# A change to a kernel

A Trainium2 kernel in raw Bass. Each change is traced through the code before it is run; then its result is given, and at the end why.

## The inputs

From the reference program:

~~~python
D_MODEL = 1024
BATCH = 1
SEQ = 2048
DEPTH = 1
DEC_BATCH = 8
DEC_SEQ = 4
PAST_LEN = 2048
PAGE_SIZE = 128
D_MIX = 1024
N_HEADS = 8
NOPE_DIM = 64
ROPE_DIM = 32
V_DIM = 64
Q_RANK = 256
KV_RANK = 128
ATT_W = N_HEADS * V_DIM
POOL_WINDOWS = (2, 4, 8, 16)
POOL_GROUPS = len(POOL_WINDOWS)
POOL_W = 256
POOL_GW = POOL_W // POOL_GROUPS
POOL_HIST = max(POOL_WINDOWS) - 1
CONV_W = D_MIX - ATT_W - POOL_W
CONV_K = 31
CONV_HIST = CONV_K - 1
IN_COLS = Q_RANK + KV_RANK + ROPE_DIM + POOL_W + 2 * CONV_W + D_MIX
SPLIT_AT = (Q_RANK,
            Q_RANK + KV_RANK,
            Q_RANK + KV_RANK + ROPE_DIM,
            Q_RANK + KV_RANK + ROPE_DIM + POOL_W,
            Q_RANK + KV_RANK + ROPE_DIM + POOL_W + 2 * CONV_W)
ATT_SCALE = (NOPE_DIM + ROPE_DIM) ** -0.5
ROPE_THETA = 10000.0
Q_BLOCK = 128
EPS = 1e-6
kernel_name = 'hymba_mla_pool_conformer_decode_step'
_drawn_inputs = setup_inputs
def setup_inputs(seed: int = 0) -> dict:
    key = jax.random.key(seed)
    ks = jax.random.split(key, 32)
    f32 = jnp.float32
    n_pages = PAST_LEN // PAGE_SIZE
    n_used = DEC_BATCH * n_pages
    n_phys = n_used + max(1, n_used // 4)
    def nrm(k, shape, scale=1.0):
        return scale * jax.random.normal(k, shape, f32)
    def gain(k, shape):
        return 1.0 + 0.1 * jax.random.normal(k, shape, f32)
    page_table = jax.random.permutation(ks[4], n_phys)[:n_used].reshape(DEC_BATCH, n_pages).astype(jnp.int32)
    return {
        'x_prompt': nrm(ks[0], (BATCH, SEQ, D_MODEL)),
        'x_sample': nrm(ks[1], (DEC_BATCH, DEC_SEQ, D_MODEL)),
        'cache_ckv': nrm(ks[2], (DEPTH, n_phys, PAGE_SIZE, KV_RANK)),
        'cache_krope': nrm(ks[3], (DEPTH, n_phys, PAGE_SIZE, ROPE_DIM)),
        'page_table': page_table,
        'state_pool': nrm(ks[5], (DEPTH, DEC_BATCH, POOL_HIST, POOL_W)),
        'state_conv': nrm(ks[6], (DEPTH, DEC_BATCH, CONV_HIST, CONV_W), 0.5),
        'norm_pre': gain(ks[7], (DEPTH, D_MODEL)),
        'w_in': nrm(ks[8], (DEPTH, D_MODEL, IN_COLS), D_MODEL ** -0.5),
        'q_norm': gain(ks[9], (DEPTH, Q_RANK)),
        'w_uq': nrm(ks[10], (DEPTH, Q_RANK, N_HEADS * (NOPE_DIM + ROPE_DIM)), Q_RANK ** -0.5),
        'kv_norm': gain(ks[11], (DEPTH, KV_RANK)),
        'w_uk': nrm(ks[12], (DEPTH, KV_RANK, N_HEADS, NOPE_DIM), KV_RANK ** -0.5),
        'w_uv': nrm(ks[13], (DEPTH, KV_RANK, N_HEADS, V_DIM), KV_RANK ** -0.5),
        'pool_w': nrm(ks[14], (DEPTH, POOL_GROUPS, POOL_GW, POOL_GW), POOL_GW ** -0.5),
        'pool_scale': gain(ks[15], (DEPTH, POOL_W)),
        'conv_dw': nrm(ks[16], (DEPTH, CONV_K, CONV_W), CONV_K ** -0.5),
        'conv_b': nrm(ks[17], (DEPTH, CONV_W), 0.02),
        'conv_ln_g': gain(ks[18], (DEPTH, CONV_W)),
        'conv_ln_b': nrm(ks[19], (DEPTH, CONV_W), 0.02),
        'conv_pw': nrm(ks[20], (DEPTH, CONV_W, CONV_W), CONV_W ** -0.5),
        'w_out': nrm(ks[21], (DEPTH, D_MIX, D_MODEL), D_MIX ** -0.5),
        'norm_post': gain(ks[22], (DEPTH, D_MODEL)),
    }
def setup_inputs(seed=0):
    import zlib
    import numpy as np
    out = dict(_drawn_inputs(seed))
    spreads = {}
    factors = {'cache_krope': 3.063, 'q_norm': 5.24, 'conv_b': 3.694, 'conv_ln_b': 6.494}
    for name, (base, spread) in spreads.items():
        noise = np.random.default_rng([zlib.crc32(name.encode()), seed]).standard_normal(out[name].shape)
        drawn = base * np.exp(spread * noise) if base else spread * noise
        out[name] = __import__('jax').numpy.asarray(drawn.astype(out[name].dtype))
    for name, factor in factors.items():
        out[name] = (out[name] * factor).astype(out[name].dtype)
    return out
~~~

## The kernel

This version passes the check below. Parts that the changes do not touch are left out, as marked.

~~~python
from contextlib import ExitStack
import concourse.bass as bass
from concourse import mybir
from concourse.alu_op_type import AluOpType as ALU
F32 = mybir.dt.float32
F32R = mybir.dt.float32r
BF16 = mybir.dt.bfloat16
I32 = mybir.dt.int32
ACT = mybir.ActivationFunctionType
AXX = mybir.AxisListType.X
P = 128
D_MODEL, D_MIX = 1024, 1024
SEQ, DEC_BATCH, DEC_SEQ = 2048, 8, 4
SAMPLES = DEC_BATCH * DEC_SEQ
HEADS, NOPE, ROPE, VDIM = 8, 64, 32, 64
HALF = ROPE // 2
Q_RANK, KV_RANK = 256, 128
POOL_W, CONV_W = 256, 256
POOL_HIST, CONV_K = 15, 31
CONV_HIST = CONV_K - 1
ATT_W = HEADS * VDIM
PAGE, N_PAGES = 128, 16
EPS = 1e-6
GROUP = 512
TILES = GROUP // P
GROUPS = SEQ // GROUP
KC = D_MODEL // P
TOK_COLS = Q_RANK + KV_RANK + ROPE
IN1 = TOK_COLS + 2 * CONV_W + POOL_W
QC, CC = Q_RANK // P, CONV_W // P
UH = POOL_HIST + 1
PASSES = ((0, 0), (1, 0), (0, 1))
# ... lines 33 to 41 left out
class Banks:
# ... lines 43 to 45 left out
        self.done = [sem(f"{name}_done{b}") for b in range(self.n)]
        self.free = [sem(f"{name}_free{b}") for b in range(self.n)]
    def count(self, it, job):
        return it * self.per + job // self.n + 1
    def wait_free(self, eng, it, job):
        eng.wait_ge(self.free[job % self.n], self.count(it, job))
        return self.t[job % self.n]
    def wait_done(self, eng, it, job):
        eng.wait_ge(self.done[job % self.n], self.count(it, job))
        return self.t[job % self.n]
def stage1(nc, a, keep):
    ctx = ExitStack()
    with ctx:
        def sb(name, shape, dt=F32):
            return ctx.enter_context(nc.sbuf_tensor(name, shape, dt))
# ... lines 61 to 64 left out
        ident, rstd_all = keep["ident"], keep["rstd_all"]
        w_in = sb("w_in", [P, 2, KC, IN1], F32R)
# ... lines 67 to 72 left out
        conv_b, inv_w = cols[:, 16:18], cols[:, 18:20]
        dw = cols[:, 20:].rearrange("p (c k) -> p c k", c=CC)
        g_kv = sb("g_kv", [P, KV_RANK])
        half, eps = sb("half", [P, 2 * TILES]), sb("eps", [P, 2 * TILES])
        zero, inv_rank = sb("zero", [P, 1]), sb("inv_rank", [P, 2 * TILES])
# ... lines 78 to 84 left out
        with nc.sbuf_tensor("stage", [P, 2, IN1], F32) as stage, nc.Block() as block:
            @block.sync
            def _(sp):
# ... lines 88 to 95 left out
            def _(act):
# ... lines 97 to 101 left out
            def _(dve):
# ... lines 103 to 114 left out
        hT = sb("hT", [P, 2, KC, GROUP], F32R)
        xtok = sb("xtok", [P, D_MODEL])
        junk = sb("junk", [P, Q_RANK], BF16)
        ssx, rx = sb("ssx", [P, TILES]), sb("rx", [P, TILES])
        ssq, rq = sb("ssq", [P, 2 * TILES]), sb("rq", [P, 2 * TILES])
        rb = sb("rb", [P, GROUP])
        zt = sb("zt", [P, TILES, TOK_COLS])
        krd = sb("krd", [P, TILES, P])
        rope4 = sb("rope4", [P, 4, TILES, HALF])
# ... lines 124 to 126 left out
        cst = sb("cst", [P, TILES, ROPE])
        sg = sb("sg", [P, GROUP])
        krt = sg
        aT = sb("aT", [P, CC, CONV_HIST + GROUP])
# ... lines 131 to 136 left out
        st6, mv, ry = sb("st6", [P, TILES, 6]), sb("mv", [P, TILES, 2]), sb("ry", [P, TILES])
        qst, kst = sb("qst", [P, 2, GROUP]), sb("kst", [P, 2, GROUP])
        aS = sb("aS", [P, CC, DEC_BATCH, CONV_HIST + DEC_SEQ])
        uS = sb("uS", [P, CC, DEC_BATCH, UH + DEC_SEQ])
        pw, plw = sb("pw", [P, CC, CONV_W]), sb("plw", [P, CC, P])
        mm = Banks(sem, "mm", [ctx.enter_context(nc.psum_tensor(f"mm{i}", [P, GROUP], F32)) for i in range(4)], 28)
        tr = Banks(sem, "tr", [ctx.enter_context(nc.psum_tensor(f"tr{i}", [P, GROUP], F32)) for i in range(2)], 6)
        cv = Banks(sem, "cv", [ctx.enter_context(nc.psum_tensor(f"cv{i}", [P, GROUP], F32)) for i in range(2)], 6)
        s = {n: sem(n) for n in (
            "const", "split", "hT_free", "xtok_ld", "xtok_free", "rx", "rx_free", "rb", "u_ld",
            "sgate", "sig", "aval", "glu", "a_free", "upool", "u_free", "conv", "z", "zt_free", "ckv_out",
            "ssq", "rq", "nrm", "kr", "krd_free", "kr_out", "hi", "pair", "krt", "krt_out", "cs_ld", "cst_ld", "cs_free",
            "qst", "kst", "d", "pool", "mv", "ry", "yn", "act", "prep", "tail_out", "rmid", "stats", "x_hi", "rstd", "vmid")}
        xt_ld = [sem(f"xt_ld{i}") for i in range(4)]
# ... lines 151 to 161 stand in the diff
                self.n, self.tiles, self.rows = (SAMPLES, 1, SAMPLES) if smp else (GROUP, TILES, P)
            def wait(self, eng, name, per, n):
                eng.wait_ge(s[name] if isinstance(name, str) else name, self.it * per + n)
            def bl(self, ap):
                return ap.rearrange("p (b l) -> p b l", l=DEC_SEQ) if self.smp else ap
        def over_groups(eng, group, tail, between=None):
            group(Group(0, False), None)
            with eng.Fori(1, GROUPS) as it:
# ... lines 170 to 172 left out
            group(Group(GROUPS, True), Group(GROUPS - 1, False))
            tail(Group(GROUPS, True))
        with nc.Block() as block:
            @block.sync
            def _(sp):
# ... lines 178 to 180 left out
                sp.dma_start(aS[:, :, :, 0:CONV_HIST], a["state_conv"]).then_inc(s["const"], 16)
                sp.dma_start(uS[:, :, :, 1:UH], a["state_pool"]).then_inc(s["const"], 16)
                def store_rest(G, uses):
                    rows = bass.ds(SEQ if G.smp else G.it * GROUP, G.n)
                    for n in uses:
                        G.wait(sp, "kst", KST, n + 1)
                        src = kst[:, n % 2, 0:G.n]
                        if n < 4:
                            dst = a["KT"][n * P:(n + 1) * P, rows]
                        elif n < 8:
                            if G.smp:
                                src = kst[0:SAMPLES, n % 2, :]
                                dst = a["V"][SEQ + (n - 4) * SAMPLES:SEQ + (n - 3) * SAMPLES, :]
                            else:
                                src = kst[:, n % 2, :]
                                dst = a["V"][bass.ds(G.it * GROUP + (n - 4) * P, P), :]
                        else:
                            dst = a["Y"][ATT_W + (n - 8) * P:ATT_W + (n - 7) * P, rows]
                        sp.dma_start(dst, src).then_inc(k_out[n % 2], 16)
                def tail(G):
                    store_rest(G, range(10, KST))
                def group(G, before):
                    it = G.it
                    first = SEQ if G.smp else it * GROUP
                    rows = bass.ds(first, G.n)
                    G.wait(sp, "cs_free", 1, 1)
# ... lines 207 to 214 stand in the diff
                    if G.smp:
                        sp.dma_start(a["ckv_s"], lat[:, 0, :]).then_inc(s["ckv_out"], 16)
                        G.wait(sp, "kr", 1, 2)
                        sp.dma_start(a["krope_s"], rot[:, 0, :]).then_inc(s["kr_out"], 16)
                    else:
# ... lines 220 to 225 stand in the diff
                        G.wait(sp, "qst", HEADS, h + 1)
                        sp.dma_start(a["QT"][h * P:(h + 1) * P, rows], qst[:, h % 2, 0:G.n]).then_inc(q_out[h % 2], 16)
                    store_rest(G, range(10))
                def histories():
                    sp.wait_ge(s["u_free"], GROUPS + 1)
                    sp.dma_start(a["pool_p"].rearrange("(c p) n -> p c n", p=P), uT[:, :, 1:UH]).then_inc(s["tail_out"], 16)
                    sp.wait_ge(s["a_free"], GROUPS + 1)
                    sp.dma_start(a["conv_p"].rearrange("(c p) n -> p c n", p=P), aT[:, :, 0:CONV_HIST]).then_inc(s["tail_out"], 16)
                over_groups(sp, group, tail, histories)
                sp.dma_start(a["pool_s"], uS[:, :, :, DEC_SEQ + 1:]).then_inc(s["tail_out"], 16)
                sp.dma_start(a["conv_s"], aS[:, :, :, DEC_SEQ:]).then_inc(s["tail_out"], 16)
                sp.wait_ge(s["tail_out"], 64)
                for name in ("ckv_out", "kr_out", "krt_out"):
                    sp.wait_ge(s[name], 16 * (GROUPS + 2))
                for i in range(2):
                    sp.wait_ge(q_out[i], 16 * (HEADS // 2 * (GROUPS + 1) + 1))
                    sp.wait_ge(k_out[i], 16 * (KST // 2 * (GROUPS + 1) + 1))
            @block.gpsimd
            def _(pool):
# ... lines 245 to 250 left out
                def load_chunk(first, k):
                    pool.dma_start(xbuf(k), a["xT"][k * P:(k + 1) * P, bass.ds(first, GROUP)]).then_inc(xt_ld[k % 4], 16)
                for k in range(4):
                    load_chunk(0, k)
                pool.memset(krd[:, :, :], 0.0).then_inc(s["prep"], 1)
                pool.memset(aT[:, :, 0:CONV_HIST], 0.0).then_inc(s["prep"], 1)
# ... lines 257 to 261 left out
                def rms_x(value):
                    pool.tensor_tensor(ssx[:, :], ssx[:, :], eps[:, 0:TILES], ALU.add).then_inc(s["rmid"], 1)
                    pool.wait_ge(s["rmid"], value)
                    pool.tensor_tensor(rx[:, :], ssx[:, :], half[:, 0:TILES], ALU.pow).then_inc(s["rx"], 1)
# ... lines 266 to 268 left out
                def second_parts(g):
                    for k in range(KC):
                        pool.wait_ge(s["x_hi"], g * KC + k + 1)
                        pool.tensor_tensor(hT[:, 1, k, :], xbuf(k), f32(hT[:, 0, k, :]), ALU.subtract).then_inc(s["split"], 1)
                        if k + 4 < KC:
                            pool.wait_ge(s["split"], g * KC + k + 1)
                            load_chunk(g * GROUP, k + 4)
                def inv_std(G):
                    nt, rows = G.tiles, G.rows
                    G.wait(pool, "mv", TILES, nt)
                    pool.tensor_tensor(mv[0:rows, 0:nt, 1], mv[0:rows, 0:nt, 1], eps[0:rows, 0:nt], ALU.add).then_inc(s["vmid"], 1)
                    G.wait(pool, "vmid", 1, 1)
                    pool.tensor_tensor(ry[0:rows, 0:nt], mv[0:rows, 0:nt, 1], half[0:rows, 0:nt], ALU.pow).then_inc(s["ry"], 1)
                second_parts(0)
                pool.wait_ge(s["xtok_free"], TILES)
                rms_x(1)
                def group(G, before):
                    it, n, nt, rows = G.it, G.n, G.tiles, G.rows
                    done = [0]
                    def step(ins):
                        ins.then_inc(s["pool"], 1)
                        done[0] += 1
                        G.wait(pool, "pool", POOL_OPS, done[0])
                    if not G.smp:
# ... lines 293 to 298 stand in the diff
                        v = aS[:, c, :, CONV_HIST:] if G.smp else aT[:, c, CONV_HIST:]
                        pool.tensor_tensor(v, v, G.bl(sg[:, 0:n]), ALU.mult).then_inc(s["glu"], 1)
                        if before and c == 0:
                            inv_std(before)
                    G.wait(pool, "upool", CC, CC)
                    L = UH + (DEC_SEQ if G.smp else GROUP)
                    def cut(t, c0, c1, p0, lo, hi):
                        if not G.smp:
# ... lines 307 to 311 left out
                    def both(c0, c1, f):
                        if not G.smp:
                            return [f(c0, c1)]
                        return [f(c, c + 1) for c in range(c0, c1)]
                    def add(dst, src, c0, c1, p0, lo, w):
# ... lines 317 to 331 left out
                    if not G.smp:
                        for k in (2, 3):
                            load_chunk(it * GROUP + GROUP, k)
                    for c in range(CC):
                        if G.smp:
                            part = sA[:, :, :].rearrange("p c n -> p (c n)")[:, c * DEC_BATCH * L:(c + 1) * DEC_BATCH * L].rearrange("p (b n) -> p b n", b=DEC_BATCH)[:, :, UH:]
                            last = pool.tensor_tensor(part, part, spread(inv_w[:, c:c + 1], part), ALU.mult)
                        else:
                            step(pool.tensor_tensor(sA[:, c, UH:2 * UH], sA[:, c, UH:2 * UH],
                                                    icnt[:, bass.ds(it, 1), c, :].rearrange("p o n -> p (o n)"), ALU.mult))
                            last = pool.tensor_tensor(sA[:, c, 2 * UH:L], sA[:, c, 2 * UH:L], spread(inv_w[:, c:c + 1], sA[:, c, 2 * UH:L]), ALU.mult)
                        step(last)
                    for c in range(CC):
                        pool.tensor_tensor(cut(sA, c, c + 1, 0, UH, L), cut(sA, c, c + 1, 0, UH, L), cut(u, c, c + 1, 0, UH, L),
                                           ALU.subtract).then_inc(s["d"], 1)
# ... lines 347 to 368 stand in the diff
                        G.wait(pool, "rx_free", 1, 1)
                        rms_x(it + 2)
                    assert G.smp or done[0] == POOL_OPS, done
                over_groups(pool, group, inv_std)
            @block.scalar
            def _(act):
                def load_xtok(row):
                    act.dma_start(xtok[:, :], a["x"][bass.ds(row, P), :]).then_inc(s["xtok_ld"], 16)
                def square_x(g, j):
                    act.wait_ge(s["xtok_ld"], g * (16 * TILES) + 16 * (j + 1))
                    act.activation(xtok[:, :], xtok[:, :], ACT.Square, scale=D_MODEL ** -0.5, accum_out=ssx[:, j:j + 1]).then_inc(s["xtok_free"], 1)
                    act.wait_ge(s["xtok_free"], g * TILES + j + 1)
                    if j + 1 < TILES:
                        load_xtok(g * GROUP + (j + 1) * P)
                def first_part(g, k):
                    act.wait_ge(xt_ld[k % 4], g * (4 * KC) + 16 * (k // 4 + 1))
                    act.activation(hT[:, 0, k, :], xbuf(k), ACT.Copy).then_inc(s["x_hi"], 1)
# ... lines 386 to 391 left out
                def stage_out(G, u, banks, job, rows_=P, cols_=None, **scale):
# ... lines 393 to 395 left out
                    act.activation(kst[0:rows_, u % 2, 0:w], bank[0:rows_, 0:w], ACT.Copy, **scale).then_inc(s["kst"], 1)
                    G.wait(act, "kst", KST, u + 1)
                    act.sem_inc(banks.free[job % banks.n], 1)
                def tail(G):
                    n = G.n
                    cv.wait_done(act, G.it, YB + 1)
                    for c in range(CC):
                        bank = cv.wait_done(act, G.it, YB + c)
                        act.activation(ya[:, c, 0:n], bank[:, 0:n], ACT.Silu, scale=ln_g[:, c:c + 1], bias=ln_b[:, c:c + 1]).then_inc(s["act"], 1)
                        G.wait(act, "act", CC, c + 1)
                        act.sem_inc(cv.free[(YB + c) % cv.n], 1)
                    for c in range(CC):
                        stage_out(G, 10 + c, cv, CV + c)
                def group(G, before):
# ... lines 410 to 425 stand in the diff
                        bank = mm.wait_done(act, it, TOK0 + j)
                        act.activation(zt[0:rows, j, :], bank[0:rows, 0:TOK_COLS], ACT.Copy, scale=rx[0:rows, j:j + 1]).then_inc(s["z"], 1)
                        G.wait(act, "z", TILES, j + 1)
                        act.sem_inc(mm.free[(TOK0 + j) % mm.n], 1)
                        act.activation(junk[0:rows, 0:Q_RANK], zt[0:rows, j, 0:Q_RANK], ACT.Square,
                                       accum_out=ssq[0:rows, j:j + 1]).then_inc(s["ssq"], 1)
                        G.wait(act, "ssq", 2 * TILES, 2 * j + 1)
# ... lines 433 to 439 stand in the diff
                        act.activation(dst, bank[:, 0:n], ACT.Copy).then_inc(s["hi"], 1)
                    bank = tr.wait_done(act, it, T_KR)
                    G.wait(act, "krt_out", 16, 16)
                    act.activation(krt[NOPE:P, 0:n], bank[NOPE:P, 0:n], ACT.Copy).then_inc(s["krt"], 1)
                    G.wait(act, "krt", 1, 1)
                    act.sem_inc(tr.free[T_KR % tr.n], 1)
                    if not G.smp:
                        G.wait(act, "hT_free", 1, 1)
                        G.wait(act, "rx", 1, 1)
                        for k in range(6):
                            first_part(it + 1, k)
                            if k in (3, 5):
                                square_x(it + 1, k // 4)
                    for u in range(8):
                        if u < 4:
                            stage_out(G, u, mm, K0 + u)
                        else:
# ... lines 457 to 464 stand in the diff
            @block.vector
            def _(dve):
                dve.wait_ge(s["prep"], 5)
                dve.wait_ge(s["const"], 80)
                def stats(G):
                    rows = G.rows
# ... lines 471 to 475 left out
                    for j in range(G.tiles):
                        G.wait(dve, "yn", 2 * TILES, j + 1)
                        dve.sem_inc(s["stats"], 1)
                        dve.bn_aggr(mv[0:rows, j, :], st6[0:rows, j, :]).then_inc(s["mv"], 1)
                def normalise(G):
                    rows = G.rows
                    G.wait(dve, "ry", 1, 1)
                    for j in range(G.tiles):
                        v = cv.t[(YF + j // 2) % cv.n][0:rows, (j % 2) * CONV_W:(j % 2 + 1) * CONV_W]
                        dve.tensor_scalar(yn[0:rows, j, :], v, mv[0:rows, j, 0:1], ry[0:rows, j:j + 1], ALU.subtract, ALU.mult).then_inc(s["yn"], 1)
# ... lines 486 to 512 stand in the diff
                    for c in range(CC):
                        bank = mm.wait_done(dve, it, T0 + 2 * c)
                        if c:
                            G.wait(dve, "glu", CC, 1)
                        dve.tensor_tensor(sg[:, 0:n], bank[:, 0:n], rb[:, 0:n], ALU.mult).then_inc(s["sgate"], 1)
                        G.wait(dve, "sgate", CC, c + 1)
                        dve.sem_inc(mm.free[(T0 + 2 * c) % mm.n], 1)
                        if before and c:
                            normalise(before)
                        run(4 * c)
                        bank = mm.wait_done(dve, it, T0 + 2 * c + 1)
                        dst = aS[:, c, :, CONV_HIST:] if G.smp else aT[:, c, CONV_HIST:]
                        dve.tensor_tensor(dst, G.bl(bank[:, 0:n]), G.bl(rb[:, 0:n]), ALU.mult).then_inc(s["aval"], 1)
                        G.wait(dve, "aval", CC, c + 1)
                        dve.sem_inc(mm.free[(T0 + 2 * c + 1) % mm.n], 1)
                        if before and c == 0:
                            stats(before)
                        run(4)
                    G.wait(dve, "u_free", 1, 1)
                    for c in range(CC):
                        bank = mm.wait_done(dve, it, T0 + 4 + c)
                        dst = uS[:, c, :, UH:] if G.smp else uT[:, c, UH:]
# ... lines 535 to 549 stand in the diff
                        hi, lo = (cq[:, i, q, 0:n] if q < QC else ckv[:, i, 0:n] for i in range(2))
                        dve.tensor_tensor(lo, bank[:, 0:n], f32(hi), ALU.subtract).then_inc(s["pair"], 1)
                        G.wait(dve, "pair", 3, q + 1)
# ... lines 553 to 569 stand in the diff
                pe.wait_ge(s["const"], 80)
                def product(out, pairs):
                    for i, (w, x) in enumerate(pairs):
                        for q, (pw_, px) in enumerate(PASSES):
                            last = pe.matmul(out, w(pw_), x(px), start=(i == 0 and q == 0), stop=(i == len(pairs) - 1 and q == 2))
                    return last
                def to_tokens(G):
                    nt, rows = G.tiles, G.rows
                    G.wait(pe, "conv", CONV_OPS, CONV_OPS)
                    for q in range(2):
                        bank = cv.wait_free(pe, G.it, YF + q)
                        for j in (2 * q, 2 * q + 1):
                            for c in range(CC if j < nt else 0):
                                last = pe.transpose(bank[0:rows, (j % 2) * CONV_W + c * P:(j % 2) * CONV_W + (c + 1) * P],
                                                    y[:, c, j * P:j * P + rows], ident[:, :])
                        if 2 * q < nt:
                            last.then_inc(cv.done[(YF + q) % cv.n], 1)
                        else:
                            pe.sem_inc(cv.done[(YF + q) % cv.n], 1)
                def to_channels(G):
                    nt, rows = G.tiles, G.rows
                    G.wait(pe, "yn", 2 * TILES, 2 * nt)
                    for c in range(CC):
                        bank = cv.wait_free(pe, G.it, YB + c)
                        for j in range(nt):
                            last = pe.transpose(bank[:, j * P:j * P + rows], yn[0:rows, j, c * P:(c + 1) * P], ident[0:rows, 0:rows])
                        last.then_inc(cv.done[(YB + c) % cv.n], 1)
                def pointwise(G):
                    n = G.n
                    G.wait(pe, "act", CC, CC)
                    for c in range(CC):
                        bank = cv.wait_free(pe, G.it, CV + c)
                        for k in range(CC):
                            last = pe.matmul(bank[:, 0:n], pw[:, k, c * P:(c + 1) * P], ya[:, k, 0:n], start=(k == 0), stop=(k == CC - 1))
                        last.then_inc(cv.done[(CV + c) % cv.n], 1)
                def tail(G):
                    to_tokens(G)
                    to_channels(G)
# ... lines 608 to 644 stand in the diff
                            G.wait(pe, "kr", 1, 2)
                        bank = tr.wait_free(pe, it, T_CQ + q)
                        for j in range(nt):
                            src = zt[0:rows, j, q * P:(q + 1) * P] if q < 3 else krd[0:rows, j, :]
                            last = pe.transpose(bank[:, j * P:j * P + rows], src, ident[0:rows, 0:rows])
                        last.then_inc(tr.done[(T_CQ + q) % tr.n], 1)
                    pe.wait_ge(tr.done[T_KR % tr.n], tr.count(it, T_KR))
                    pe.sem_inc(s["zt_free"], 1)
                    pe.sem_inc(s["krd_free"], 1)
                    G.wait(pe, "pair", 3, 2)
                    for h in range(HEADS):
                        bank = mm.wait_free(pe, it, Q0 + h)
                        product(bank[:, 0:n], [(lambda i, k=k: w_uq[:, i, k, h * P:(h + 1) * P], lambda i, k=k: cq[:, i, k, 0:n])
                                               for k in range(QC)]).then_inc(mm.done[(Q0 + h) % mm.n], 1)
                    G.wait(pe, "pair", 3, 3)
                    for q in range(4):
                        bank = mm.wait_free(pe, it, K0 + q)
                        product(bank[:, 0:n], [(lambda i: w_uk[:, i, q * P:(q + 1) * P], lambda i: ckv[:, i, 0:n])]).then_inc(mm.done[(K0 + q) % mm.n], 1)
                    for j in range(4):
                        bank = mm.wait_free(pe, it, V0 + j)
                        t0 = 0 if G.smp else j * P
                        product(bank[0:rows, :], [(lambda i: ckv[:, i, t0:t0 + rows], lambda i: w_uv[:, i, :])]).then_inc(mm.done[(V0 + j) % mm.n], 1)
                    G.wait(pe, "d", CC, CC)
                    for c in range(CC):
                        bank = mm.wait_free(pe, it, PL0 + c)
# ... lines 670 to 675 left out
                        pe.matmul(out, plw[:, c, :], d, start=True, stop=True).then_inc(mm.done[(PL0 + c) % mm.n], 1)
                    tr.wait_free(pe, it, T_SPARE)
# ... lines 678 to 680 left out
def stage2(nc, a, keep):
    ctx = ExitStack()
    with ctx:
        def sb(name, shape, dt=F32):
            return ctx.enter_context(nc.sbuf_tensor(name, shape, dt))
        def sem(name):
            return ctx.enter_context(nc.semaphore("s2_" + name))
        ident, rden = keep["ident"], keep["rden"]
# ... lines 689 to 703 left out
        J = len(jobs)
        sc = Banks(sem, "sc", [ctx.enter_context(nc.psum_tensor(f"sc{i}", [P, GROUP], F32)) for i in range(5)], J)
        tr = Banks(sem, "tr", [ctx.enter_context(nc.psum_tensor(f"tp{i}", [P, GROUP], F32)) for i in range(2)], J)
# ... lines 707 to 717 left out
        for n, (_, g) in ends.items():
# ... lines 719 to 725 left out
        first = [(lambda i: q2[:, 0, i, :], qraw[:, :]), (lambda i: k2[0:NOPE, 0, i, :], kraw[0:NOPE, :]),
                 (lambda i: v2[:, 0, :, i * VDIM:(i + 1) * VDIM], vraw[:, :, :])]
        first = [(lambda i, b=b: k2[NOPE:P, b, i, :], kraw[NOPE:P, :]) for b in range(2)] + first
        with nc.Block() as block:
            @block.sync
            def _(sp):
# ... lines 732 to 763 left out
            def _(pool):
# ... lines 765 to 774 left out
                def split(b, before):
# ... lines 776 to 779 left out
                        pool.tensor_tensor(dst(1), src, f32(dst(0)), ALU.subtract).then_inc(s["split"], 1)
                    pool.wait_ge(s["split"], before + SP_N)
                pool.wait_ge(s["first_lo"], 5)
                pool.sem_inc(s["split"], SP_N)
# ... lines 784 to 789 left out
            def _(pe):
# ... lines 791 to 837 left out
            def _(act):
# ... lines 839 to 847 left out
                def hi(i, n):
                    hf, t, c, w, last = jobs[n]
                    bank = tr.wait_done(act, i, n)
                    if t % 4 == 0:
                        before = [e for e in ends if e < n]
# ... lines 853 to 877 left out
            def _(dve):
# ... lines 879 to 895 left out
                mxc, count = [], 0
# ... lines 897 to 928 left out
def stage3(nc, a, keep):
    ctx = ExitStack()
    with ctx:
        def sb(name, shape, dt=F32):
            return ctx.enter_context(nc.sbuf_tensor(name, shape, dt))
        def ps(name):
            return ctx.enter_context(nc.psum_tensor(name, [P, GROUP], F32))
        def sem(name):
            return ctx.enter_context(nc.semaphore("s3_" + name))
        ident = keep["ident"]
        B4 = 4
        PAST = N_PAGES * PAGE
        CH = PAST // GROUP
# ... lines 942 to 955 left out
        lat = sb("lat", [P, B4, N_PAGES, KV_RANK])
        kr = sb("kr", [P, B4, N_PAGES, ROPE])
# ... lines 958 to 983 left out
        with nc.Block() as block:
            @block.sync
            def _(sp):
# ... lines 987 to 1013 left out
            def _(pool):
# ... lines 1015 to 1042 left out
            def _(pe):
# ... lines 1044 to 1104 left out
            def _(act):
                act.wait_ge(s["zero"], 3)
                with act.Fori(0, 2) as i:
                    for c in range(CH + 1):
                        if c == 0:
                            act.wait_ge(s["nm"], i + 1)
                        src = sc[c][:, :] if c < CH else snew[:, :]
# ... lines 1112 to 1114 left out
            def _(dve):
# ... lines 1116 to 1179 left out
def stage4(nc, a, keep):
    ctx = ExitStack()
    with ctx:
        def sb(name, shape, dt=F32):
            return ctx.enter_context(nc.sbuf_tensor(name, shape, dt))
        def sem(name):
            return ctx.enter_context(nc.semaphore("s4_" + name))
        ident, rstd_all, rden = keep["ident"], keep["rstd_all"], keep["rden"]
# ... lines 1188 to 1193 left out
        half, eps = sb("half4", [P, 1]), sb("eps4", [P, 1])
        stage = sb("stage4", [P, WB, D_MODEL])
        xraw = sb("xraw", [P, 2, KC, P])
        hT = sb("hT4", [P, 2, 2, KC, P], F32R)
# ... lines 1198 to 1205 left out
        sq, rq = sb("sq4", [P, 2, 2]), sb("rq4", [P, 2, 2])
        mm = [ctx.enter_context(nc.psum_tensor(f"m4_{i}", [P, GROUP], F32)) for i in range(4)]
        tp = [ctx.enter_context(nc.psum_tensor(f"t4_{i}", [P, GROUP], F32)) for i in range(2)]
# ... lines 1209 to 1222 left out
        with nc.Block() as block:
            @block.sync
            def _(sp):
# ... lines 1226 to 1263 left out
            def _(pool):
# ... lines 1265 to 1272 left out
                def split(t, b):
                    pool.wait_ge(s["x_hi"], t + 1)
                    pool.tensor_tensor(hT[:, b, 1, :, :], xraw[:, b, :, :], f32(hT[:, b, 0, :, :]), ALU.subtract).then_inc(s["split"], 1)
# ... lines 1276 to 1300 left out
            def _(pe):
# ... lines 1302 to 1341 left out
            def _(act):
# ... lines 1343 to 1384 left out
            def _(dve):
# ... lines 1386 to 1417 left out
def build(nc, a):
    with nc.sbuf_tensor("ident", [P, P], F32) as ident, nc.sbuf_tensor("rstd_all", [P, GROUPS * TILES + 1], F32) as rstd_all:
# ... lines 1420 to 1423 left out
        with nc.sbuf_tensor("rden", [P, HEADS, GROUPS * TILES + 1], F32) as rden:
            keep["rden"] = rden
            stage2(nc, a, keep)
            with nc.sbuf_tensor("w_gate", [P, 2, KC, D_MIX], F32R) as w_gate:
# ... lines 1428 to 1432 left out
def _arrange(np, i):
# ... lines 1434 to 1452 left out
    dw = i["conv_dw"][0]
# ... lines 1454 to 1463 left out
    cos, sin = np.cos(ang).astype(f), np.sin(ang).astype(f)
# ... lines 1465 to 1515 left out
~~~

## The check

Each version is built for the chip and then run in the instruction-level simulator with its race detector on. The run must end, and the outputs must be finite and agree with the reference within bounds. A version can fail by a data race, a semaphore race, a deadlock, NaN or inf, wrong values, a read of memory that it has not written, or a refusal by the build. The simulator fills memory that was never written with NaN and refuses most reads of bytes that still belong to an earlier tile.

## Change 1, to the kernel above

~~~diff
--- before.py
+++ after.py
@@ -151,11 +151,12 @@
         q_out, k_out = ([sem(f"{n}{i}") for i in range(2)] for n in ("q_out", "k_out"))
         def xbuf(k):
             return xT[:, k % 2, :] if k % 4 < 2 else sB[:, k % 2, 0:GROUP]
-        T0, TOK0, Q0, K0, V0, PL0 = 0, 6, 10, 18, 22, 26
+        TOK0, T0, Q0, K0, V0, PL0 = 0, 4, 10, 18, 22, 26
         T_R, T_CQ, T_CKV, T_KR, T_SPARE = 0, 1, 3, 4, 5
         YF, YB, CV = 0, 2, 4
         KST = 12
         POOL_OPS, CONV_OPS = 16, CC * CONV_K
+        TAPS_OWN = 40
         class Group:
             def __init__(self, it, smp):
                 self.it, self.smp = it, smp
@@ -207,8 +208,6 @@
                     sp.dma_start(cs[:, 0:G.n], a["cs_T"][:, rows]).then_inc(s["cs_ld"], 16)
                     G.wait(sp, "kr", 1, 1)
                     sp.dma_start(cst[:, :, :], a["cs_tok"][bass.ds(GROUPS if G.smp else it, 1), :, :, :].rearrange("o p j n -> (o p) j n")).then_inc(s["cst_ld"], 16)
-                    if before:
-                        tail(before)
                     G.wait(sp, "nrm", 2 * TILES, 2 * G.tiles)
                     lat = zt[0:G.rows, 0:G.tiles, Q_RANK:Q_RANK + KV_RANK]
                     rot = krd[0:G.rows, 0:G.tiles, NOPE:NOPE + ROPE]
@@ -220,6 +219,8 @@
                         sp.dma_start(a["ckv_p"][rows, :].rearrange("(j p) n -> p j n", p=P), lat).then_inc(s["ckv_out"], 16)
                         G.wait(sp, "kr", 1, 2)
                         sp.dma_start(a["krope_p"][rows, :].rearrange("(j p) n -> p j n", p=P), rot).then_inc(s["kr_out"], 16)
+                    if before:
+                        tail(before)
                     G.wait(sp, "krt", 1, 1)
                     sp.dma_start(a["KRT"][:, rows], krt[NOPE:P, 0:G.n]).then_inc(s["krt_out"], 16)
                     for h in range(HEADS):
@@ -293,6 +294,22 @@
                         G.wait(pool, "split", KC, KC)
                         for k in range(2):
                             load_chunk(it * GROUP + GROUP, k)
+                    G.wait(pool, "ssq", 2 * TILES, 2 * nt)
+                    step(pool.tensor_tensor(ssq[0:rows, :], ssq[0:rows, :], inv_rank[0:rows, :], ALU.mult))
+                    step(pool.tensor_tensor(ssq[0:rows, :], ssq[0:rows, :], eps[0:rows, :], ALU.add))
+                    pool.tensor_tensor(rq[0:rows, :], ssq[0:rows, :], half[0:rows, :], ALU.pow).then_inc(s["rq"], 1)
+                    G.wait(pool, "krd_free", 1, 1)
+                    G.wait(pool, "kr_out", 16, 16)
+                    x1, x2 = (zt[0:rows, 0:nt, TOK_COLS - ROPE + o:TOK_COLS - ROPE + o + HALF] for o in (0, HALF))
+                    G.wait(pool, "cst_ld", 16, 16)
+                    tab = cst[0:rows, 0:nt, :]
+                    cos, sin = tab[:, :, 0:HALF], tab[:, :, HALF:]
+                    for q, (xx, t) in enumerate(((x1, cos), (x2, sin), (x1, sin), (x2, cos))):
+                        step(pool.tensor_tensor(rope4[0:rows, q, 0:nt, :], xx, t, ALU.mult))
+                    for o in (NOPE, NOPE + ROPE):
+                        pool.tensor_tensor(krd[0:rows, 0:nt, o:o + HALF], rope4[0:rows, 0, 0:nt, :], rope4[0:rows, 1, 0:nt, :], ALU.subtract)
+                        last = pool.tensor_tensor(krd[0:rows, 0:nt, o + HALF:o + ROPE], rope4[0:rows, 2, 0:nt, :], rope4[0:rows, 3, 0:nt, :], ALU.add)
+                    last.then_inc(s["kr"], 1)
                     for c in range(CC):
                         G.wait(pool, "sig", CC, c + 1)
                         G.wait(pool, "aval", CC, c + 1)
@@ -347,22 +364,6 @@
                     G.wait(pool, "d", CC, CC)
                     if not G.smp:
                         copy(uT[:, :, 1:UH], uT[:, :, GROUP + 1:]).then_inc(s["u_free"], 1)
-                    G.wait(pool, "ssq", 2 * TILES, 2 * nt)
-                    step(pool.tensor_tensor(ssq[0:rows, :], ssq[0:rows, :], inv_rank[0:rows, :], ALU.mult))
-                    step(pool.tensor_tensor(ssq[0:rows, :], ssq[0:rows, :], eps[0:rows, :], ALU.add))
-                    pool.tensor_tensor(rq[0:rows, :], ssq[0:rows, :], half[0:rows, :], ALU.pow).then_inc(s["rq"], 1)
-                    G.wait(pool, "krd_free", 1, 1)
-                    G.wait(pool, "kr_out", 16, 16)
-                    x1, x2 = (zt[0:rows, 0:nt, TOK_COLS - ROPE + o:TOK_COLS - ROPE + o + HALF] for o in (0, HALF))
-                    G.wait(pool, "cst_ld", 16, 16)
-                    tab = cst[0:rows, 0:nt, :]
-                    cos, sin = tab[:, :, 0:HALF], tab[:, :, HALF:]
-                    for q, (xx, t) in enumerate(((x1, cos), (x2, sin), (x1, sin), (x2, cos))):
-                        step(pool.tensor_tensor(rope4[0:rows, q, 0:nt, :], xx, t, ALU.mult))
-                    for o in (NOPE, NOPE + ROPE):
-                        pool.tensor_tensor(krd[0:rows, 0:nt, o:o + HALF], rope4[0:rows, 0, 0:nt, :], rope4[0:rows, 1, 0:nt, :], ALU.subtract)
-                        last = pool.tensor_tensor(krd[0:rows, 0:nt, o + HALF:o + ROPE], rope4[0:rows, 2, 0:nt, :], rope4[0:rows, 3, 0:nt, :], ALU.add)
-                    last.then_inc(s["kr"], 1)
                     if not G.smp:
                         second_parts(it + 1)
                         G.wait(pool, "xtok_free", TILES, 2 * TILES)
@@ -410,16 +411,6 @@
                     it, n, nt, rows = G.it, G.n, G.tiles, G.rows
                     if not G.smp:
                         load_xtok(it * GROUP + GROUP)
-                    bank = tr.wait_done(act, it, T_R)
-                    act.activation(rb[:, 0:n], bank[:, 0:n], ACT.Copy).then_inc(s["rb"], 1)
-                    G.wait(act, "rb", 1, 1)
-                    act.sem_inc(tr.free[T_R], 1)
-                    act.activation(rstd_all[0:rows, bass.ds(GROUPS * TILES if G.smp else it * TILES, nt)], rx[0:rows, 0:nt], ACT.Copy)
-                    for c in range(CC):
-                        G.wait(act, "sgate", CC, c + 1)
-                        act.activation(sg[:, 0:n], sg[:, 0:n], ACT.Sigmoid).then_inc(s["sig"], 1)
-                    if before:
-                        tail(before)
                     G.wait(act, "zt_free", 1, 1)
                     G.wait(act, "ckv_out", 16, 16)
                     for j in range(nt):
@@ -433,7 +424,17 @@
                         act.activation(junk[0:rows, 0:KV_RANK], zt[0:rows, j, Q_RANK:Q_RANK + KV_RANK], ACT.Square,
                                        accum_out=ssq[0:rows, TILES + j:TILES + j + 1]).then_inc(s["ssq"], 1)
                         G.wait(act, "ssq", 2 * TILES, 2 * j + 2)
+                    bank = tr.wait_done(act, it, T_R)
+                    act.activation(rb[:, 0:n], bank[:, 0:n], ACT.Copy).then_inc(s["rb"], 1)
+                    G.wait(act, "rb", 1, 1)
+                    act.sem_inc(tr.free[T_R], 1)
+                    act.activation(rstd_all[0:rows, bass.ds(GROUPS * TILES if G.smp else it * TILES, nt)], rx[0:rows, 0:nt], ACT.Copy)
                     act.sem_inc(s["rx_free"], 1)
+                    for c in range(CC):
+                        G.wait(act, "sgate", CC, c + 1)
+                        act.activation(sg[:, 0:n], sg[:, 0:n], ACT.Sigmoid).then_inc(s["sig"], 1)
+                    if before:
+                        tail(before)
                     for q in range(3):
                         bank = tr.wait_done(act, it, T_CQ + q)
                         dst = cq[:, 0, q, 0:n] if q < QC else ckv[:, 0, 0:n]
@@ -457,8 +458,8 @@
                             stage_out(G, u, mm, V0 + u - 4, rows, ATT_W)
                         if not G.smp and u < 2:
                             first_part(it + 1, 6 + u)
-                        if not G.smp and u in (2, 5):
-                            square_x(it + 1, 2 + u // 4)
+                        if not G.smp and u in (4, 7):
+                            square_x(it + 1, 1 + u // 4 + u // 7)
                     for c in range(CC):
                         stage_out(G, 8 + c, mm, PL0 + c, scale=pool_s[:, c:c + 1])
                 over_groups(act, group, tail)
@@ -486,27 +487,39 @@
                     G.wait(dve, "yn", 2 * TILES, 2 * G.tiles)
                     for q in range(2):
                         dve.sem_inc(cv.free[(YF + q) % cv.n], 1)
+                def taps(G, first, stop):
+                    for m in range(first, stop):
+                        c, k = divmod(m, CONV_K)
+                        if k == 0:
+                            G.wait(dve, "glu", CC, c + 1)
+                        src = aS[:, c, :, k:k + DEC_SEQ] if G.smp else aT[:, c, k:k + GROUP]
+                        out = G.bl(y[:, c, 0:G.n])
+                        if k == 0:
+                            dve.tensor_scalar(out, src, dw[:, c, 0:1], conv_b[:, c:c + 1], ALU.mult, ALU.add).then_inc(s["conv"], 1)
+                        else:
+                            G.wait(dve, "conv", CONV_OPS, m)
+                            dve.scalar_tensor_tensor(out, src, dw[:, c, k:k + 1], out, ALU.mult, ALU.add).then_inc(s["conv"], 1)
                 def tail(G):
+                    taps(G, TAPS_OWN, CONV_OPS)
                     stats(G)
                     normalise(G)
                 def group(G, before):
                     it, n, nt, rows = G.it, G.n, G.tiles, G.rows
-                    def taps():
-                        for c in range(CC):
-                            G.wait(dve, "glu", CC, c + 1)
-                            for k in range(CONV_K):
-                                src = aS[:, c, :, k:k + DEC_SEQ] if G.smp else aT[:, c, k:k + GROUP]
-                                out = G.bl(y[:, c, 0:n])
-                                if k == 0:
-                                    dve.tensor_scalar(out, src, dw[:, c, 0:1], conv_b[:, c:c + 1], ALU.mult, ALU.add).then_inc(s["conv"], 1)
-                                else:
-                                    G.wait(dve, "conv", CONV_OPS, c * CONV_K + k)
-                                    dve.scalar_tensor_tensor(out, src, dw[:, c, k:k + 1], out, ALU.mult, ALU.add).then_inc(s["conv"], 1)
-                                yield
-                    tap = taps()
+                    if before:
+                        taps(before, TAPS_OWN, CONV_OPS)
+                        before.wait(dve, "conv", CONV_OPS, CONV_OPS)
+                        dve.tensor_copy(aT[:, :, 0:CONV_HIST], aT[:, :, GROUP:]).then_inc(s["a_free"], 1)
+                    ran = [0]
                     def run(count):
-                        for _ in range(count):
-                            next(tap, None)
+                        taps(G, ran[0], min(ran[0] + count, TAPS_OWN))
+                        ran[0] = min(ran[0] + count, TAPS_OWN)
+                    G.wait(dve, "rq", 1, 1)
+                    for j in range(nt):
+                        G.wait(dve, "z", TILES, j + 1)
+                        lat = zt[0:rows, j, 0:Q_RANK]
+                        dve.tensor_scalar(lat, lat, rq[0:rows, j:j + 1], None, ALU.mult).then_inc(s["nrm"], 1)
+                        lat = zt[0:rows, j, Q_RANK:Q_RANK + KV_RANK]
+                        dve.scalar_tensor_tensor(lat, lat, rq[0:rows, TILES + j:TILES + j + 1], g_kv[0:rows, :], ALU.mult, ALU.mult).then_inc(s["nrm"], 1)
                     G.wait(dve, "rb", 1, 1)
                     G.wait(dve, "a_free", 1, 1)
                     G.wait(dve, "krt_out", 16, 16)
@@ -535,15 +548,7 @@
                         dve.tensor_tensor(dst, G.bl(bank[:, 0:n]), G.bl(rb[:, 0:n]), ALU.mult).then_inc(s["upool"], 1)
                         G.wait(dve, "upool", CC, c + 1)
                         dve.sem_inc(mm.free[(T0 + 4 + c) % mm.n], 1)
-                        run(10 if c == 0 else 0)
-                    run(26)
-                    G.wait(dve, "rq", 1, 1)
-                    for j in range(nt):
-                        G.wait(dve, "z", TILES, j + 1)
-                        lat = zt[0:rows, j, 0:Q_RANK]
-                        dve.tensor_scalar(lat, lat, rq[0:rows, j:j + 1], None, ALU.mult).then_inc(s["nrm"], 1)
-                        lat = zt[0:rows, j, Q_RANK:Q_RANK + KV_RANK]
-                        dve.scalar_tensor_tensor(lat, lat, rq[0:rows, TILES + j:TILES + j + 1], g_kv[0:rows, :], ALU.mult, ALU.mult).then_inc(s["nrm"], 1)
+                        run(6)
                     for q in range(3):
                         G.wait(dve, "hi", 3, q + 1)
                         bank = tr.t[(T_CQ + q) % tr.n]
@@ -553,17 +558,14 @@
                         dve.sem_inc(tr.free[(T_CQ + q) % tr.n], 1)
                     G.wait(dve, "cs_ld", 16, 16)
                     for h in range(HEADS):
-                        run(2)
+                        run(1)
                         bank = mm.wait_done(dve, it, Q0 + h)
                         G.wait(dve, q_out[h % 2], 16 * HEADS // 2, 16 * (h // 2 + 1))
                         dve.tensor_tensor(qst[:, h % 2, 0:n], bank[:, 0:n], cs[:, 0:n], ALU.mult).then_inc(s["qst"], 1)
                         G.wait(dve, "qst", HEADS, h + 1)
                         dve.sem_inc(mm.free[(Q0 + h) % mm.n], 1)
                     dve.sem_inc(s["cs_free"], 1)
-                    run(CONV_OPS)
-                    G.wait(dve, "conv", CONV_OPS, CONV_OPS)
-                    if not G.smp:
-                        dve.tensor_copy(aT[:, :, 0:CONV_HIST], aT[:, :, GROUP:]).then_inc(s["a_free"], 1)
+                    run(TAPS_OWN)
                 over_groups(dve, group, tail)
             @block.tensor
             def _(pe):
@@ -608,37 +610,37 @@
                     pointwise(G)
                 def group(G, before):
                     it, n, nt, rows = G.it, G.n, G.tiles, G.rows
+                    for j in range(nt):
+                        bank = mm.wait_free(pe, it, TOK0 + j)
+                        t0 = j * P
+                        for k in range(KC):
+                            if j == 0:
+                                G.wait(pe, "split", KC, k + 1)
+                            for q, (pw_, px) in enumerate(PASSES):
+                                last = pe.matmul(bank[0:rows, 0:TOK_COLS], hT[:, pw_, k, t0:t0 + rows], w_in[:, px, k, 0:TOK_COLS],
+                                                 start=(k == 0 and q == 0), stop=(k == KC - 1 and q == 2))
+                        last.then_inc(mm.done[(TOK0 + j) % mm.n], 1)
+                    for j in range(nt, TILES):
+                        mm.wait_free(pe, it, TOK0 + j)
+                        pe.sem_inc(mm.done[(TOK0 + j) % mm.n], 1)
+                        pe.sem_inc(mm.free[(TOK0 + j) % mm.n], 1)
+                    G.wait(pe, "rx", 1, 1)
+                    bank = tr.wait_free(pe, it, T_R)
+                    for j in range(nt):
+                        last = pe.transpose(bank[:, j * P:j * P + rows], rx[0:rows, j:j + 1].broadcast_to([rows, P]), ident[0:rows, 0:rows])
+                    last.then_inc(tr.done[T_R], 1)
                     for b in range(6):
                         bank = mm.wait_free(pe, it, T0 + b)
                         for k in range(KC):
-                            if b == 0:
-                                G.wait(pe, "split", KC, k + 1)
                             c0 = TOK_COLS + b * P
                             for q, (pw_, px) in enumerate(PASSES):
                                 last = pe.matmul(bank[:, 0:n], w_in[:, pw_, k, c0:c0 + P], hT[:, px, k, 0:n],
                                                  start=(k == 0 and q == 0), stop=(k == KC - 1 and q == 2))
                         last.then_inc(mm.done[(T0 + b) % mm.n], 1)
-                        if b == 0:
-                            G.wait(pe, "rx", 1, 1)
-                            bank = tr.wait_free(pe, it, T_R)
-                            for j in range(nt):
-                                last = pe.transpose(bank[:, j * P:j * P + rows], rx[0:rows, j:j + 1].broadcast_to([rows, P]), ident[0:rows, 0:rows])
-                            last.then_inc(tr.done[T_R], 1)
                         if before and b in (1, 3, 4):
                             {1: to_tokens, 3: to_channels, 4: pointwise}[b](before)
-                    for j in range(nt):
-                        bank = mm.wait_free(pe, it, TOK0 + j)
-                        t0 = j * P
-                        last = product(bank[0:rows, 0:TOK_COLS], [
-                            (lambda i, k=k: hT[:, i, k, t0:t0 + rows], lambda i, k=k: w_in[:, i, k, 0:TOK_COLS]) for k in range(KC)])
-                        last.then_inc(mm.done[(TOK0 + j) % mm.n], 1)
-                        if j == nt - 1:
-                            pe.wait_ge(mm.done[(TOK0 + j) % mm.n], mm.count(it, TOK0 + j))
-                            pe.sem_inc(s["hT_free"], 1)
-                    for j in range(nt, TILES):
-                        mm.wait_free(pe, it, TOK0 + j)
-                        pe.sem_inc(mm.done[(TOK0 + j) % mm.n], 1)
-                        pe.sem_inc(mm.free[(TOK0 + j) % mm.n], 1)
+                    pe.wait_ge(mm.done[(T0 + 5) % mm.n], mm.count(it, T0 + 5))
+                    pe.sem_inc(s["hT_free"], 1)
                     G.wait(pe, "nrm", 2 * TILES, 2 * nt)
                     for q in range(4):
                         if q == 3:
~~~

### Trace

1. The hunks in diff order.
- Constants: `TOK0, T0 = 0, 4` (were 6, 0) renumbers the jobs on the four `mm` banks; `TAPS_OWN = 40` is new.
- sync: `tail(before)` moves after the `ckv`/`krope` stores (`kst`, `k_out`).
- gpsimd: the block making `rq`, `rope4` and `krd` and raising `kr` moves from after `d` to before the `glu` loop.
- scalar: the `zt`/`ssq` loop moves ahead of the `rb` copy, the `rstd_all` copy, the sigmoids and `tail(before)`; `square_x` moves from u = 2, 5 to u = 4, 7.
- vector: the last 22 taps and the `aT` history copy move into the next group; the `zt` normalisation moves to the front.
- tensor: the token product comes first, then the `rx` transposes, then six channel products; `hT_free` moves after the sixth.

2. Bank numbering. `count` is it*7 + job//4 + 1. TOK is jobs 0-3 on banks 0-3, T0 is jobs 4-9 on banks 0,1,2,3,0,1, and Q0 starts at 10 on bank 2. PE now issues jobs in number order. In group 0, job 4 waits `free[0]` for 2, which ACT raises after `z` for j=0. Job 8 waits `free[0]` for 3, raised by DVE after gate c=0. In the sample group, jobs 1-3 get `done` and `free` from PE itself, and job 5 then waits 4*7+2 = 30, which that `sem_inc` supplies. The counts close.

3. Token product operands. The old `product` gave `hT[:, pw_]` as stationary and `w_in[:, px]` as moving; the new loop gives the same pair, with start and stop on the same instructions. `split` is waited per k at j=0, so every `hT` read is covered.

4. Taps. `run` counts go 0, 4, 8, 12, then 18 and 24 after the two u products, then one per head to 32, and `run(TAPS_OWN)` reaches 40. The following group runs 40 to 61, waits `conv` at 62 per group, copies the history and raises `a_free`. `a_free` was raised once per prompt group before as well, and group `it` still waits it+1 with that copy ahead of it. `histories` waits 5; the fifth comes at the head of DVE's sample group, before any wait on sync's sample loads. No cycle there.

5. Can new taps overwrite `y` while PE transposes the previous group? The first new tap is in `run(4)` at c=0, after `stats(before)`. The opening lines of `stats` are left out, but `bn_aggr` needs statistics of the transposed banks. No fault is shown by the printed lines.

6. Circular waits in the new order. Pool waits `ssq`; ACT makes it from TOK banks, which need `split`, already raised by Pool. DVE waits `rq`, then gates T0. `stats(before)` needs `to_tokens` at b=1, whose `conv` wait DVE met at its group's start. `normalise(before)` needs `ry`, which Pool raises after `glu` c=0, needing sigmoid c=0 and `aval` 1. `to_channels` at b=3 needs `yn`, raised once T0+2 is done. ACT's `tail(before)` follows both sigmoids. Sync waits `nrm` and `kr` before storing uses 10 and 11, neither of which depends on those stores. No deadlock found.

7. `square_x` indices: u=4 gives 1+1+0 = 2, u=7 gives 1+1+1 = 3. With 0 and 1 from k=3 and k=5, each j appears once.

8. `rx_free` now follows the `rstd_all` activation directly, and that activation reads `rx` with no wait after it. Can Pool overwrite `rx` early? Pool also waits `G.wait(pool, "xtok_free", TILES, 2 * TILES)`, raised by later Square activations. The Trainium skill's PSUM page calls the ScalarE queue strict FIFO, so a later Square's completion covers the earlier read. Closes.

9. Who orders the write of `rx` before ACT's first read of it? The read is `act.activation(zt[0:rows, j, :], ..., scale=rx[0:rows, j:j + 1])`. It used to follow `tr.wait_done(act, it, T_R)`, and PE raised that after `G.wait(pe, "rx", 1, 1)`. That wait chain now comes after the `zt` loop. What remains ahead is `zt_free`, `ckv_out` and `mm.wait_done(act, it, TOK0 + j)`.
PE issues TOK after `mm.wait_free` and `split`; its `rx` wait is later. Pool's order is `second_parts(it + 1)` (raising `split`), then the waits on `xtok_free` and `rx_free`, then `rms_x(it + 2)`. So `split` completes before `rx` is written.
Middle trip, group 1: `rx` reaches 2 in `rms_x(2)`. ACT's only other `rx` wait, in group 0, is `G.wait(act, "rx", 1, 1)` for the value 1. `zt_free` comes from PE after group 0's `kr`, which Pool raised much earlier. `ckv_out` comes from sync after `nrm`. None follows `rms_x(2)`. The last squares precede `rms_x(2)` by `xtok_free`, but that orders ACT before Pool, not Pool before ACT. The write and the read are unordered.

10. Group 0 has the same shape: `second_parts(0)`, then `rms_x(1)`. ACT's opening lines are partly left out, so group 0 alone might be guarded there; the loop body, printed in full at the relevant point, cannot be guarded for `it` = 1 to 3.

11. `krt = sg` is an alias. ACT writes `krt[NOPE:P, 0:n]`, partitions 64-127 of `sg`; Pool's `glu` multiply reads all of `sg`. Formerly `kr` was raised after both `glu` steps, so T_KR's transposes implied them. Now `kr` precedes them.
Does another path order `glu` c=1 before the `krt` write? ACT's `tail(before)` reaches back through `yn` and `ry` to `inv_std`, which is after c=0 only. PE's `wait_free` for T_KR (job 4, bank 0) depends on DVE freeing job 2, after `pair` q=1. DVE has by then run 24 taps, and only tap 31 waits `glu` 2; the other `glu` waits are for 1. `krt_out` concerns the previous store. ACT's write and Pool's second read are unordered: a second hazard of the same kind.

12. The moved `zt` lines: Pool reads raw rope columns after `ssq`, DVE scales columns 0 to 383 after `rq`, and sync and PE wait `nrm`. ACT's rewrite next group waits `zt_free` and `ckv_out`. These close. `krd` is covered by `krd_free` and `kr_out`.

13. Weighing. No cycle, no miscount and no illegal operand was found. The removed order between Pool's `pow` into `rx` and ACT's scale operand is met first, at the first `zt` activations, and no semaphore supplies it in any loop trip. The `sg`/`krt` overlap comes later in each group. Timing may well give the right numbers, as the Pool write is short, but a race detector should report the missing order. Forecast: a data race, first on `rx`.

Verdict before the run: it fails with a data race (chance of passing: 6 in 100).

### Result

The version read memory that it had not written, or went out of bounds.

~~~text
RuntimeError: Attempt to read data for sbuf tensor rx (id: 24) accessed memory that's uninitialized
~~~

## Trying a fix

Step 9 found this fault: the `rx` in the message is ACT's unguarded `scale=rx[0:rows, j:j + 1]`, now ahead of every wait for `rms_x`. ACT must wait `rx` before the `zt` loop. Step 11's `sg`/`krt` overlap needs a `glu` wait too.

~~~diff
--- before.py
+++ after.py
@@ -414,4 +414,5 @@
                     G.wait(act, "zt_free", 1, 1)
                     G.wait(act, "ckv_out", 16, 16)
+                    G.wait(act, "rx", 1, 1)
                     for j in range(nt):
                         bank = mm.wait_done(act, it, TOK0 + j)
@@ -442,4 +443,5 @@
                     bank = tr.wait_done(act, it, T_KR)
                     G.wait(act, "krt_out", 16, 16)
+                    G.wait(act, "glu", CC, CC)
                     act.activation(krt[NOPE:P, 0:n], bank[NOPE:P, 0:n], ACT.Copy).then_inc(s["krt"], 1)
                     G.wait(act, "krt", 1, 1)
~~~

`rx` reaches `it + 1` before group `it` needs it: Pool's `rms_x` depends on squares and `rx_free` from ACT's preceding group, so no cycle. `glu` reaches 2 per group after both sigmoids, which ACT has already issued, and both `aval` products, so the second wait closes too. The count starts at zero and rises by `CC` per group. The remaining risk is another lost order in left-out lines, which the first failure hid. Chance of passing: 84 in 100.

The patched version passed the check.

The run confirms that the patch cures the unwritten read, though the patched version was not run on a chip. It does not test the `glu` wait alone. ACT gives up starting the `zt` loop before `rms_x` has finished, which its scale operand requires. One reason is too wide: "Pool's `rms_x` depends on squares and `rx_free` from ACT's preceding group". In group 0, `rms_x(1)` stands behind `second_parts(0)` and the `xtok_free` wait, with no `rx_free` wait.

## Why change 1 failed

The check's own rule decides here: a version can fail by a read of memory that it has not written, and the simulator refused this read of `rx`. Before the change, `tr.wait_done(act, it, T_R)` protected the read, because PE raised it after its own `rx` wait.

A chip is exposed too. By the Trainium skill's overview the engines synchronise only through semaphores, so ACT could scale by leftover bytes in the first group, or by the previous group's `rx` later.

The trace in hindsight. Step 13 went wrong. Steps 9 and 10 found the unordered read, but step 13 said timing "may well give the right numbers, as the Pool write is short" and forecast a race report. It assumed, unchecked, that Pool's write would land before ACT's read. Until that write the tile holds no values in group 0, and the `pow` in `rms_x(1)` comes after all of `second_parts(0)`, the `xtok_free` wait and an add with its own wait on `rmid`. Besides the counts of `zt_free` and `ckv_out`, the first `zt` activation waits only for the token product, which needs the splits and not `rx`.

Step 10 named group 0 but set it aside for the left-out lines of ACT, where the first trip was the one to follow.

Step 9's "`split` completes before `rx` is written" holds, and was the fact to carry into group 0. Step 11's pair on `sg` is unordered by the printed waits; the patched version orders it with the `glu` wait.

To carry over. When a reordering moves a consumer ahead of the wait that had covered one of its operands, find that operand's first write and follow the first trip: with no earlier value in the tile, the missing order can show as an unwritten read, not only as a race.
